# A change to a kernel

A Trainium2 kernel in Tile for eight cores. Each change is traced through the code before it is run; then its result is given, and at the end why.

## The inputs

From the reference program:

~~~python
D_MODEL = 2048
BATCH = 1
SEQ = 512
DEPTH = 1
SGU_WIDTH = D_MODEL // 2
SGU_CHUNK = 128
SGU_GROUPS = 8
SGU_GROUP_DIM = SGU_WIDTH // SGU_GROUPS
HY_WIDTH = D_MODEL // 2
HY_ORDER = 2
HY_SHORT = 3
HY_EMB = 33
HY_BANDS = (HY_EMB - 1) // 2
HY_FILTER_HIDDEN = 64
HY_DIRS = 2
HY_DECAY_TARGET = 1e-2
HY_FAST_DECAY = 0.3
HY_SLOW_DECAY = 1.5
HY_FILTER_INIT_SCALE = 0.05
N_BRANCHES = 2
D_FF = 4 * D_MODEL
IN_WIDTH = 2 * SGU_WIDTH + (HY_ORDER + 1) * HY_WIDTH + N_BRANCHES * D_MODEL
N_MOD = 6
DEEPNORM_ALPHA = (2.0 * DEPTH) ** 0.25
DEEPNORM_BETA = (8.0 * DEPTH) ** -0.25
LN_EPS = 1e-5
kernel_name = "hybrid_gmlp_hyena_deepnorm_adaln_block"
~~~

The reference program's inputs, by name, type and shape, before any split over the cores:

~~~text
x: bfloat16 [1, 512, 2048]
c: bfloat16 [1, 2048]
w_ada: bfloat16 [1, 2048, 12288]
b_ada: bfloat16 [1, 12288]
w_in: bfloat16 [1, 2048, 9216]
b_in: bfloat16 [1, 9216]
sgu_ln_g: bfloat16 [1, 1024]
sgu_ln_b: bfloat16 [1, 1024]
sgu_w: bfloat16 [1, 8, 128, 128]
sgu_b: bfloat16 [1, 8, 128]
hy_conv_w: bfloat16 [1, 3, 3072]
hy_conv_b: bfloat16 [1, 3072]
hy_w1: bfloat16 [1, 33, 64]
hy_b1: bfloat16 [1, 64]
hy_w2: bfloat16 [1, 64, 64]
hy_b2: bfloat16 [1, 64]
hy_freq: bfloat16 [1, 64]
hy_w3: bfloat16 [1, 64, 4096]
hy_skip: bfloat16 [1, 2, 1024]
w_branch_a: bfloat16 [1, 1024, 2048]
w_branch_b: bfloat16 [1, 1024, 2048]
w_o: bfloat16 [1, 2048, 2048]
b_o: bfloat16 [1, 2048]
ln1_g: bfloat16 [1, 2048]
ln1_b: bfloat16 [1, 2048]
w_m1: bfloat16 [1, 2048, 8192]
b_m1: bfloat16 [1, 8192]
w_m2: bfloat16 [1, 8192, 2048]
b_m2: bfloat16 [1, 2048]
ln2_g: bfloat16 [1, 2048]
ln2_b: bfloat16 [1, 2048]
~~~

## The kernel

This version passes the check below. Parts that the changes do not touch are left out, as marked.

~~~python
import math
from contextlib import contextmanager
import ml_dtypes
import numpy as np
import concourse.bass as bass
import concourse.tile as tile
from concourse import mybir
BF = mybir.dt.bfloat16
F32 = mybir.dt.float32
ACT = mybir.ActivationFunctionType
ALU = mybir.AluOpType
AX = mybir.AxisListType
GROUPS = [list(range(8))]
AXES = ("core_a", "core_b", "hbm")
L = 512
ALPHA = 2.0 ** 0.25
EPS = 1e-5
MAGIC = 1.5 * 2.0 ** 23
def input_shard_spec():
    return {
        "x": (None, AXES, None),
        "c": (None, AXES),
# ... lines 23 to 39 left out
def _split3(a):
    a = a.astype(np.float32)
    hi = a.astype(ml_dtypes.bfloat16)
    r = a - hi.astype(np.float32)
    mid = r.astype(ml_dtypes.bfloat16)
    lo = (r - mid.astype(np.float32)).astype(ml_dtypes.bfloat16)
    return hi, mid, lo
def _tiles(m):
    return np.ascontiguousarray(m.reshape(-1, 128, m.shape[1]).transpose(1, 0, 2))
# ... lines 49 to 75 left out
def kernel(tc, ins, outs):
    nc = tc.nc
    class Ordered:
        def __init__(self, eng, names):
            self.eng, self.names = eng, names
        def __getattr__(self, n):
            f = getattr(self.eng, n)
            if n not in self.names:
                return f
            return lambda *a, **k: tc.keep_in_program_order(f(*a, **k))
# ... lines 86 to 90 left out
    K = {n: nc.inline_tensor(a, name="const_" + n) for n, a in _constants().items()}
    I = {n: a for n, a in ins.items()}
    out = outs[0]
    dma = Ordered(nc.sync, ("dma_start",)).dma_start
    with tc.sbuf_pool(name="sb", bufs=1) as sb, tc.psum_pool(name="ps", bufs=1) as pp:
        def T(shape, dt=F32, name=None, tag=None):
            return sb.tile(list(shape), dt, name=name, tag=tag or name)
        def acc(name):
            return pp.tile([128, 512], F32, name=name, tag="acc", bufs=3)
        def ch(name):
            return pp.tile([128, 512], F32, name=name, tag="ch", bufs=3)
        turn = [0]
        def any_acc(name):
            turn[0] += 1
            return (acc, ch)[turn[0] % 2](name)
        def sm(name, shape=(128, 512), dt=F32):
            return pp.tile(list(shape), dt, name=name, tag="sm", bufs=2)
        def pinned(ins):
            seen = nc.cur_bb.bb.instructions
            at = next(i for i in range(len(seen) - 1, -1, -1) if seen[i] is ins)
            prev = next((i for i in reversed(seen[:at]) if i.engine == ins.engine), None)
            if prev is not None:
                tc.add_manual_dep(ins, prev.name, mybir.DependencyInfo(mybir.DependencyClass.NoSync, mybir.DependencyReason.DATA),
                                  reason="program order")
        @contextmanager
        def block(outs_, n, name):
            with tc.collective(replica_groups=GROUPS, shared_outs=outs_, sems=n, stream=name) as cc:
                for sig in cc.barrier_signals:
                    pinned(sig)
                yield cc
        def send(cc, i, dst, src, sync, pat, form="repeat"):
            inc = cc.remote_dma_broadcast_einops(dst, src, remote_sem=cc.sems[i], **{form: pat})
            pinned(cc.last_trigger.ins)
            cc.wait_inc(cc.sems[i], inc, acquire=[sync])
        def xchg(dst, src, pat, name):
            with block([dst], 1, name) as cc:
                send(cc, 0, dst, src, cc.shared_outs[0], pat)
# ... lines 128 to 132 left out
        def load_wada1(i):
            dma(out=wada1[:, :, i * 1024:(i + 1) * 1024], in_=wav[:, :, i * 1024:(i + 1) * 1024])
# ... lines 135 to 138 left out
        dma(out=xt[:, 0:1024], in_=I["x"][0][:, 0:1024])
# ... lines 140 to 164 left out
        KS = [2 * r + j for j in range(2) for r in range(8)]
        def load_win(k):
            dma(out=win[:, k], in_=w5[k * 128:(k + 1) * 128, 2:5, bass.ds(pid * 128, 128)])
        def load_gate(g, a, z):
            dma(out=wgt[:, g, a:z, :], in_=w4[:, g, a:z, bass.ds(pid * 256, 256)])
        def load_uv(g, a, z):
            dma(out=wuv[:, g, a:z, :], in_=wz[:, g, a:z, bass.ds(pid * 128, 128)])
        load_win(0)
        load_gate(0, 0, 2)
        w3 = T([64, 4, 128], BF, "w3", tag="a1")
        wind = T([128, 4, 128], BF, "wind", tag="a2")
        skr = T([1, 2, 128], BF, "skr")
        ct = T([128, 16384], BF, "ct")
        xz = rt[:, 8192:16384]
        xall = [xz[:, a:z].rearrange("p (r f) -> p r f", r=8) for a, z in ((0, 2048), (2048, 4096), (4096, 6144), (6144, 8192))]
        def xk(k):
            return xall[k // 4].rearrange("p r (k t) -> p k r t", t=64)[:, k % 4]
        def xf(k):
            return ct[:, k * 512:(k + 1) * 512]
        wo = ct[:, 8192:12288].rearrange("p (k c) -> p k c", c=256)
        gt = ct[:, 12288:14336].rearrange("p (n a c) -> p n a c", n=4, c=128)
        spec = ct[:, 14336:16384].rearrange("p (k i o c) -> p k i o c", k=4, i=2, o=2)
        et = T([128, 16384], BF, "et")
        kdft = et[:, 0:2048].rearrange("p (i a n f) -> p i a n f", i=2, a=2, n=2)
        fdft = et[:, 4096:6144].rearrange("p (i n f) -> p i n f", i=2, n=2)
        idft = et[:, 6144:8192].rearrange("p (i n f) -> p i n f", i=2, n=4)
        yall = [et[:, 0:4096].rearrange("p (r f) -> p r f", r=8), et[:, 8192:12288].rearrange("p (r f) -> p r f", r=8)]
        wba = et[:, 12288:14336].rearrange("p (k c) -> p k c", c=256)
        wbb = et[:, 14336:16384].rearrange("p (k c) -> p k c", c=256)
        xto = T([128, 2, 512], BF, "xto")
        pxt = [sm(f"pxt{j}", (128, 512), BF) for j in range(2)]
        def warm(n):
            p = acc("warm")
            for _ in range(n):
                pe.matmul(p[:].rearrange("p (n c) -> p n c", n=4), ones[:], ones[:].unsqueeze(1).to_broadcast([128, 4, 128]), start=True, stop=True)
        def transpose_x(j):
            for k in range(8):
                pe.transpose(pxt[j][:, k * 64:(k + 1) * 64], xt[:, (8 * j + k) * 128:(8 * j + k + 1) * 128], eye[0:64, 0:64])
# ... lines 203 to 208 left out
        pc = pp.tile([128, 2], BF, name="pc", tag="ch", bufs=3)
# ... lines 210 to 217 left out
        hl = T([64, 2, 512], BF, "hl", tag="q3")
        def sin_layer(p_in, b, nm, mid=None):
            y = T([64, 512], F32, "sy" + nm, tag=f"q{b}")
            v.tensor_scalar(y[:], p_in, fb[:, 2:3], fb[:, b:b + 1], ALU.mult, ALU.add)
            if mid:
                mid()
            n = T([64, 512], F32, "sn" + nm, tag="q2")
            v.tensor_scalar(n[:], y[:], MAGIC, MAGIC, ALU.add, ALU.subtract)
            v.tensor_tensor(y[:], y[:], n[:], ALU.subtract)
            return y
        def first_layer():
            pr0 = pp.tile([128, 4], BF, name="pr0", tag="ch", bufs=3)
            pe.transpose(pr0[0:64, 0:3], rowsf[:], eye[0:3, 0:3])
            col0 = T([64, 3], F32, "col0")
            v.tensor_copy(col0[:], pr0[0:64, 0:3])
            v.tensor_scalar(fb[:, 2:3], col0[:, 2:3], 1.0 / (2 * math.pi), None, ALU.mult)
            v.tensor_scalar(fb[:, 0:2], col0[:, 0:2], fb[:, 2:3], None, ALU.mult)
            p1 = acc("p1")
            for i in range(3):
                pe.matmul(p1[0:64, :], w1[:], feats[:, i, :], start=(i == 0), stop=(i == 2))
            return p1
        def first_sin(p1, mid):
            y1 = sin_layer(p1[0:64, :], 0, "1", mid)
            y1s.append(y1)
        y1s = []
        def second_layer():
            p2 = acc("p2")
            for i in range(2):
                pe.matmul(p2[0:64, :], w2r[:], hl[:, i, :], start=(i == 0), stop=(i == 1))
            return p2
        def modpart(lo, hi, wsl, nm, p=None, mid=None):
            n = hi - lo
            pm = p or any_acc("pm" + nm)
            for q in range(n):
                if mid and q == n // 2:
                    mid()
                for j in range(2):
                    pe.matmul(pm[:, q:q + 1], wsl(j, q), csil[:, j:j + 1], start=(j == 0), stop=(j == 1))
            part = T([128, n], F32, "mpart" + nm)
            s.copy(part[:], pm[:, 0:n])
            return part
        def modsum(al, lo, hi):
            v.tensor_reduce(mods[:, lo:hi], al.rearrange("p r f -> p f r"), AX.X, ALU.add)
            v.tensor_tensor(mods[:, lo:hi], mods[:, lo:hi], badc[:, lo:hi], ALU.add)
        pb = sm("pb", (128, 96), BF)
        badc = T([128, 96], F32, "badc")
        def bias():
            pe.transpose(pb[:], badar[:], eye[0:96, 0:96])
            v.tensor_copy(badc[:], pb[:])
            v.tensor_scalar(badc[:, 16:32], badc[:, 16:32], 1.0, None, ALU.add)
        def mpiece(h, nm, p=None, mid=None):
            return modpart(0, 16, lambda j, q: wada1[:, j, (q // 8 * 16 + 8 * h + q % 8) * 128:(q // 8 * 16 + 8 * h + q % 8 + 1) * 128], nm, p=p, mid=mid)
        mv = mods[:, 0:32].rearrange("p (s h k) -> p h s k", s=2, h=2)
        bav = badc[:, 0:32].rearrange("p (s h k) -> p h s k", s=2, h=2)
        def modsum1(h, al):
            v.tensor_reduce(mv[:, h], al[:].rearrange("p r (s k) -> p s k r", s=2), AX.X, ALU.add)
            v.tensor_tensor(mv[:, h], mv[:, h], bav[:, h], ALU.add)
        def modulate(k):
            v.tensor_scalar(xf(k).rearrange("p (r t) -> p r t", r=8), xk(k), mods[:, 16 + k:17 + k], mods[:, k:k + 1], ALU.mult, ALU.add)
        mpa = mpiece(0, "a", None, lambda: warm(1))
# ... lines 278 to 303 left out
        dma(out=fdft, in_=K["fdft"][:, :, :, :])
        load_uv(0, 0, 8)
        dma(out=idft, in_=K["idft"][:, :, :, :])
# ... lines 307 to 309 left out
        dma(out=wba, in_=I["w_branch_a"][0].rearrange("(k p) c -> p k c", p=128))
        dma(out=wbb, in_=I["w_branch_b"][0].rearrange("(k p) c -> p k c", p=128))
        wada2 = rt[:].rearrange("p (b j c) -> p b j c", b=4, j=2)
        wm1 = rt[:].rearrange("p (b k c) -> p b k c", b=4, k=16)
        l2r = T([128, 3, 256], BF, "l2r")
        def load_ada(a, z):
            for i in range(a, z):
                dma(out=wada2[:, i], in_=wav[:, :, 4096 + i * 2048:6144 + i * 2048])
        w3p = T([64, 2, 2, 128], BF, "w3p", tag="a3")
        def w3_sums():
            v.tensor_tensor(w3p[:, 0], w3[:, 0:2], w3[:, 2:4], ALU.add)
            v.tensor_tensor(w3p[:, 1], w3[:, 0:2], w3[:, 2:4], ALU.subtract)
        def filt(n):
            p = (acc if n == 2 else sm)(f"pg{n}")
            pe.matmul(p[:], h2f[:, n * 128:(n + 1) * 128], w3p[:].rearrange("h a b c -> h (a b c)"), start=True, stop=True)
            v.tensor_tensor(gt[:, n], p[:].rearrange("p (a c) -> p a c", c=128),
                            wind[:, n, :].unsqueeze(1).to_broadcast([128, 4, 128]), ALU.mult)
            if n == 0:
                v.scalar_tensor_tensor(gt[0:1, 0, 0:2, :], skr[:], 1.0 / 512.0, gt[0:1, 0, 0:2, :], ALU.mult, ALU.add)
        pacc = {g: ch(f"pin{g}") for g in (2, 3, 4)}
        pg0 = [acc(f"pgt0{j}") for j in range(2)]
        def inproj(k):
            for g in (2, 3, 4):
                pe.matmul(pacc[g][:], win[:, k, g - 2, :], xf(k), start=(k == 0), stop=(k == 15))
            for j in range(2):
                pe.matmul(pg0[j][:], wgt[:, 0, k, j * 128:(j + 1) * 128], xf(k), start=(k == 0), stop=(k == 15))
        def spectrum(kt):
            ps = [sm(f"psp{kt}{a}") for a in range(2)]
            for a in range(2):
                for ri in range(2):
                    for n in range(2):
                        pe.matmul(ps[a][:, ri * 256:(ri + 1) * 256], kdft[:, ri, a, n, kt * 128:(kt + 1) * 128],
                                  gt[:, 2 * a + n, 2 * ri:2 * ri + 2, :].rearrange("p a c -> p (a c)"), start=(n == 0), stop=(n == 1))
            se = T([128, 512], F32, f"se{kt}", tag="q3")
            s.copy(se[:], ps[0][:])
            for a, op in ((0, ALU.add), (1, ALU.subtract)):
                v.tensor_tensor(spec[:, kt + 2 * a].rearrange("p a b c -> p (a b c)"), se[:], ps[1][:], op)
# ... lines 347 to 371 left out
        mal = [T([128, 8, 16], F32, f"mal1{h}") for h in range(2)]
        xown = T([128, 8, 2, 64], BF, "xown", tag="st1")
        with block([mal[0][:], mal[1][:]] + xall, 6, "in") as cc:
# ... lines 375 to 377 left out
            def first_tiles():
                modsum1(0, mal[0])
                modulate(0)
                modulate(1)
# ... lines 382 to 391 left out
            transpose_x(1)
            s.copy(xto[:, 1, 0:256], pxt[1][:, 0:256])
            inproj(2)
            inproj(3)
            p2 = second_layer()
            mpb1 = mpiece(1, "b1", sm("pmb1"))
            y2 = sin_layer(p2[0:64, :], 1, "2")
            h2f = T([64, 512], BF, "h2f", tag="a4")
            s.activation(h2f[:], y2[:], ACT.Sin, scale=6.283185)
            send(cc, 2, mal[1][:], mpb1[:], mal[1][:], "R p f -> S p R f")
            send(cc, 3, xall[2], xto[:, 1, 0:256], xall[2], "R p f -> S p R f")
            s.copy(xto[:, 1, 256:512], pxt[1][:, 256:512])
            send(cc, 5, xall[3], xto[:, 1, 256:512], xall[3], "R p f -> S p R f")
            for k in range(4, 8):
                inproj(k)
            modsum1(1, mal[1])
            for k in range(8, 16):
                modulate(k)
        load_ada(0, 1)
        wsT = T([128, 128], BF, "wsT")
        rsr = T([1, 128], F32, "rsr", tag="vsq")
        lbr = T([1, 128], F32, "lbr")
        cola = T([128, 21], F32, "cola")
        rb = T([128, 128], F32, "rb")
        def sgu_rows(i):
            if i == 0:
                pwt = sm("pwt", (128, 128), BF)
                pe.transpose(pwt[:], sgw[:], eye[:])
                s.copy(wsT[:], pwt[:])
            elif i == 1:
                prs = sm("prs")
                pe.matmul(prs[0:1, 0:128], ones[:, 0:1], wsT[:], start=True, stop=True)
                s.copy(rsr[:], prs[0:1, 0:128])
                s.copy(lbr[:], lbrb[:])
            elif i == 2:
                prb = sm("prb")
                pe.matmul(prb[:, 0:128], lbr[:], rsr[:], start=True, stop=False)
                pe.matmul(prb[:, 0:128], ones[0:1, :], sbrb[:], start=False, stop=True)
                s.copy(rb[:], prb[:, 0:128])
            else:
                pra = sm("pra", (128, 21), BF)
                pe.transpose(pra[:], rowsa[:], eye[0:21, 0:21])
                s.copy(cola[:], pra[:])
        for i in range(8, 16):
            inproj(i)
            if i == 9:
                w3_sums()
                filt(0)
                sgu_rows(0)
            if i == 10:
                filt(1)
                sgu_rows(1)
            if i == 11:
# ... lines 445 to 459 left out
        def conv_a(g):
            s.activation(zps[g][:, 1:513], pacc[2 + g][:], ACT.Identity, bias=cola[:, 2 + g:3 + g])
            s.activation(c0s[g][:], zps[g][:, 0:512], ACT.Identity, bias=cola[:, 18 + g:19 + g], scale=cola[:, 9 + g:10 + g])
        def conv_v(g):
            zp, c0 = zps[g], c0s[g]
            v.scalar_tensor_tensor(c0[:], zp[:, 1:513], cola[:, 12 + g:13 + g], c0[:], ALU.mult, ALU.add)
            v.scalar_tensor_tensor(zc[:, g, :], zp[:, 2:514], cola[:, 15 + g:16 + g], c0[:], ALU.mult, ALU.add)
        ut = T([128, 4, 128], BF, "ut0", tag="b0")
        x1t = T([128, 4, 128], BF, "x1t", tag="b1")
        def fold(src):
            eo = T([128, 2, 256], BF, f"eo{src}", tag=("b2", "b3")[src])
            v.tensor_tensor(eo[:, 0, :], zc[:, src, 0:256], zc[:, src, 511:255:-1], ALU.add)
            v.tensor_tensor(eo[:, 1, :], zc[:, src, 0:256], zc[:, src, 511:255:-1], ALU.subtract)
            return eo
        def tok_major(src, dst, eo):
            p = sm(f"pzt{src}", (128, 512), BF)
            for n in range(4):
                pe.transpose(p[:, n * 128:(n + 1) * 128], eo[:, n // 2, n % 2 * 128:n % 2 * 128 + 128], eye[:])
            v.tensor_copy(dst[:].rearrange("p n c -> p (n c)"), p[:])
        gates = [[T([128, 512], BF, f"gate{g}{j}") for j in range(2)] for g in range(2)]
        pv = []
        def open_gate(g, j, p):
            s.activation(gates[g][j][:], p[:], ACT.Sigmoid, bias=cola[:, 5 + 2 * g + j:6 + 2 * g + j])
        def gate_steps():
            pv.append(acc("pv"))
            pe.matmul(pv[0][:].rearrange("p (n c) -> p n c", n=4), ones[0:1, :], vbr[:].unsqueeze(1).to_broadcast([1, 4, 128]),
                      start=True, stop=False, skip_group_check=True)
            for k in range(16):
                for n in range(4):
                    pe.matmul(pv[0][:, n * 128:(n + 1) * 128], xf(k)[:, n * 128:(n + 1) * 128], wuv[:, 1, k, :],
                              start=False, stop=(k == 15 and n == 3), skip_group_check=True)
                yield
            p = acc("pu")
            for k in range(16):
                pe.matmul(p[:], wuv[:, 0, k, :], xf(k), start=(k == 0), stop=(k == 15))
                if k == 15:
                    s.activation(uT[:], p[:], ACT.Gelu, bias=cola[:, 0:1])
                yield
            for j in range(2):
                p = acc(f"pgt1{j}")
                for k in range(16):
                    pe.matmul(p[:], wgt[:, 1, k, j * 128:(j + 1) * 128], xf(k), start=(k == 0), stop=(k == 15))
                    if k == 15:
                        open_gate(1, j, p)
                    yield
        steps = gate_steps()
        def fill(n):
            for _ in range(n):
                next(steps, None)
        conv_a(0)
        conv_v(0)
        eo = fold(0)
        open_gate(0, 0, pg0[0])
        conv_a(1)
        conv_a(2)
        open_gate(0, 1, pg0[1])
        uT = T([128, 512], BF, "uT", tag="a0")
        fill(13)
        tok_major(0, ut, eo)
        conv_v(1)
        eo = fold(1)
        fill(3)
        vg = T([128, 4, 128], F32, "vg", tag="q5")
        vst = T([128, 8], F32, "vst")
        vsq = T([128, 128], F32, "vsq")
        for n in range(4):
            s.activation(vg[:, n, :], pv[0][:, n * 128:(n + 1) * 128], ACT.Gelu, accum_out=vst[:, n:n + 1])
        for n in range(4):
            s.activation(vsq[:], vg[:, n, :], ACT.Square, accum_out=vst[:, 4 + n:5 + n])
        s.copy(wada2[0:1, 1:4, 0, 0:1], vst[0:1, 0:3].unsqueeze(2))
        load_ada(1, 4)
        dma(out=wo, in_=I["w_o"][0].rearrange("(k p) c -> p k c", p=128))
        vsa = T([128, 8, 8], F32, "vsa")
        with block([vsa[:], xown[:], yall[0], yall[1]], 4, "y") as cc:
            send(cc, 0, vsa[:], vst[:], vsa[:], "R p f -> S p R f")
            send(cc, 3, xown[:].rearrange("p r j t -> p r (j t)"),
                 xto[:].rearrange("p h (s q) -> p (h s) q", s=4), xown[:].rearrange("p r j t -> p r (j t)"),
                 "R p S f -> S p R f", "rearrange")
            yfs = [T([128, 4, 128], BF, f"yf{i}", tag=("b3", "a1")[i]) for i in range(2)]
            def forward(o, u):
                pf = [ch(f"pf{o}{i}") for i in range(2)]
                for i in range(2):
                    for kt in range(4):
                        for n in range(2):
                            pe.matmul(pf[i][:, kt * 128:(kt + 1) * 128], fdft[:, i, n, kt * 128:(kt + 1) * 128], u[:, 2 * i + n, :],
                                      start=(n == 0), stop=(n == 1))
                return pf
            def product(o, pf):
                uc = pf[0][:].rearrange("p (k c) -> p k c", c=128)
                us = pf[1][:].rearrange("p (k c) -> p k c", c=128)
                kr = spec[:, :, 0, o, :]
                ki = spec[:, :, 1, o, :]
                tmp = [T([128, 4, 128], BF, f"ct{i}", tag=f"q{i}") for i in range(4)]
                v.tensor_tensor(tmp[0][:], uc, kr, ALU.mult)
                v.tensor_tensor(tmp[3][:], uc, ki, ALU.mult)
                v.tensor_tensor(tmp[1][:], us, ki, ALU.mult)
                v.tensor_tensor(yfs[0][:], tmp[0][:], tmp[1][:], ALU.subtract)
                v.tensor_tensor(tmp[2][:], us, kr, ALU.mult)
                v.tensor_tensor(yfs[1][:], tmp[2][:], tmp[3][:], ALU.add)
            t2 = [T([128, 512], F32, f"cvt{i}", tag=f"z{i}") for i in range(2)]
            for i in range(2):
                pool.tensor_scalar(t2[i][:], zps[2][:, 1 + i:513 + i], cola[:, 14 + 3 * i:15 + 3 * i], None, ALU.mult)
                pool.tensor_tensor(zc[:, 2, :] if i else c0s[2][:], c0s[2][:], t2[i][:], ALU.add)
            pf = forward(0, ut)
            fill(3)
            tok_major(1, x1t, eo)
            product(0, pf)
            fill(13)
            pi = ch("pi0")
            for i in range(2):
                for n in range(2):
                    for kt in range(4):
                        c = (2 * i + n) * 128
                        pe.matmul(pi[:, c:c + 128], idft[:, i, kt, n * 128:(n + 1) * 128], yfs[i][:, kt, :], start=(kt == 0), stop=(kt == 3))
            ut1 = T([128, 4, 128], BF, "ut1", tag="b2")
            um = [T([128, 2, 256], BF, f"um{i}", tag=f"q{i}") for i in range(2)]
# ... lines 576 to 579 left out
            for i in range(2):
                v.tensor_tensor(ut1[:, 2 * i:2 * i + 2, :].rearrange("p n c -> p (n c)"), um[i][:, 0, :], um[i][:, 1, :], ALU.add)
            prw = sm("prw", (128, 16), BF)
            pe.transpose(prw[:, 0:15], rowsb[:], eye[0:15, 0:15])
            colb = T([128, 15], F32, "colb")
# ... lines 585 to 610 left out
            send(cc, 1, yall[0], ya[:], yall[0], "R p f -> S p R f")
            fill(5)
            pi = ch("pi1")
            for i in range(2):
                for kt in range(4):
                    pe.matmul(pi[:, i * 256:(i + 1) * 256], yfs[i][:, kt, :], idft[:, i, kt, :], start=(kt == 0), stop=(kt == 3))
            yb = T([128, 512], BF, "yb", tag="b4")
            di = T([128, 256], F32, "di", tag="q2")
            s.copy(di[:], pi[:, 256:512])
            sd = T([128, 2, 256], F32, "sd", tag="q3")
            v.tensor_tensor(sd[:, 0, :], pi[:, 0:256], di[:], ALU.add)
            v.tensor_tensor(sd[:, 1, :], pi[:, 0:256], di[:], ALU.subtract)
            v.tensor_tensor(yb[:, 0:256], sd[:, 0, :], zc[:, 2, 0:256], ALU.mult)
            v.tensor_tensor(yb[:, 511:255:-1], sd[:, 1, :], zc[:, 2, 511:255:-1], ALU.mult)
            send(cc, 2, yall[1], yb[:], yall[1], "R p f -> S p R f")
        fill(64)
        mpb = modpart(32, 80, lambda j, q: wada2[:, q // 16, j, q % 16 * 128:(q % 16 + 1) * 128], "b")
        malb = T([128, 8, 48], F32, "malb", tag="mal")
        mixall = ct[:, 0:8192].rearrange("p (h r j f) -> p h r j f", h=2, r=8, j=2)
        qall = T([128, 2, 8, 2, 258], BF, "qall", tag="RD")
        stall = T([8, 2, 2, 512], BF, "stall", tag="SZ")
        malg = T([128, 8, 16], F32, "malg")
        ta = T([128, 2, 512], F32, "ta", tag="RJ")
        m1v = I["w_m1"][0].rearrange("(k p) c -> p k c", p=128)
        m2v = I["w_m2"][0].rearrange("(r f p) c -> p f r c", r=8, f=8)
        wm2 = et[:].rearrange("p (f r c) -> p f r c", f=8, r=8)
        def load_wm1(c):
            for q in range(2):
                dma(out=wm1[:, c, 8 * q:8 * q + 8, :], in_=m1v[:, 8 * q:8 * q + 8, c * 256:(c + 1) * 256])
        s.copy(wm1[0:1, 0, 0:16:8, 0:1], mpb[0:1, 0:2].unsqueeze(2))
        load_wm1(0)
        def bra(h):
            hs = slice(h * 256, (h + 1) * 256)
            for j in range(2):
                p = acc(f"pa{h}{j}")
                for k in range(8):
                    pe.matmul(p[:, 0:256], wba[:, k, j * 128:(j + 1) * 128], yall[0][:, k, hs], start=(k == 0), stop=(k == 7))
                v.tensor_tensor(ta[:, j, hs], p[:, 0:256], gates[0][j][:, hs], ALU.mult)
        lng = T([128, 32], F32, "lng")
        own = T([128, 4, 2], F32, "own")
        gall = T([128, 16], F32, "gall")
        ball = T([128, 16], F32, "ball")
        gown = T([128, 2], F32, "gown")
        gbo = T([128, 2], F32, "gbo")
        with block([mixall, qall[:], stall[:], malg[:], malb[:]], 12, "mid") as cc:
            send(cc, 11, malb[:], mpb[:], malb[:], "R p f -> S p R f")
            plr = sm("plr", (128, 32), BF)
            pe.transpose(plr[:], lrow[:], eye[0:32, 0:32])
            v.tensor_copy(lng[:], plr[:])
            bra(0)
            for h in range(2):
                hs = slice(h * 256, (h + 1) * 256)
                for j in range(2):
                    mix = T([128, 256], BF, f"mix{h}{j}", tag=f"b{2 * h + j}")
                    p = ch(f"pbh{h}{j}")
                    for k in range(8):
                        pe.matmul(p[:, 0:256], wbb[:, k, j * 128:(j + 1) * 128], yall[1][:, k, hs], start=(k == 0), stop=(k == 7))
                    tb = T([128, 256], F32, f"tb{j}", tag=("a2", "a4")[j])
                    v.tensor_tensor(tb[:], p[:, 0:256], gates[1][j][:, hs], ALU.mult)
                    v.tensor_tensor(mix[:], tb[:], ta[:, j, hs], ALU.add)
                    send(cc, 2 * h + j, mixall[:, h, :, j, :], mix[:], mixall[:, h, :, j, :], "R p f -> S p R f")
                if h:
                    v.tensor_copy(wm1[0:1, 1, 0:16:8, 0:1], mix[0:1, 0:2].unsqueeze(2))
                    load_wm1(1)
                if h == 0:
                    bra(1)
            modsum(malb[:], 32, 80)
            for i in range(3):
                v.tensor_copy(own[:, i, :], mods[:, bass.ds(pidv * 2 + (32 + 16 * i), 2)])
            v.tensor_tensor(gbo[:], own[:, 0, :], colb[:, 1:3], ALU.mult)
            xb = [T([128, 512], F32, f"xb{j}", tag=f"q{2 + j}") for j in range(2)]
            for j in range(2):
                v.tensor_scalar(xb[j][:].rearrange("p (r t) -> p r t", t=64), xown[:, :, j, :], ALPHA, gbo[:, j:j + 1], ALU.mult, ALU.add)
            v.scalar_tensor_tensor(gown[:], own[:, 2, :], 1.0, colb[:, 3:5], ALU.add, ALU.mult)
            v.scalar_tensor_tensor(gall[:], mods[:, 64:80], 1.0, lng[:, 0:16], ALU.add, ALU.mult)
            v.scalar_tensor_tensor(ball[:], mods[:, 64:80], 1.0, lng[:, 16:32], ALU.add, ALU.mult)
            v.tensor_tensor(ball[:], ball[:], mods[:, 48:64], ALU.add)
            qf = qall[:, 0].rearrange("p r j f -> p (r j) f")
            v.tensor_copy(qf[:, :, 256], gall[:])
            v.tensor_copy(qf[:, :, 257], ball[:])
            r1 = T([128, 2, 512], F32, "r1", tag="RJ")
            rbf = T([128, 2, 512], BF, "rbf", tag="q4")
            rsq = T([128, 2, 512], BF, "rsq", tag="q5")
            def project(h, j):
                hs = slice(h * 256, (h + 1) * 256)
                q = T([128, 256], BF, f"qs{h}{j}", tag=("b4", "a3", "b2", "b3")[2 * h + j])
                p = any_acc(f"po{h}{j}")
                for i, k in enumerate(KS):
                    pe.matmul(p[:, 0:256], wo[:, k, j * 128:(j + 1) * 128], mixall[:, h, k // 2, k % 2, :], start=(i == 0), stop=(i == 15))
                v.scalar_tensor_tensor(r1[:, j, hs], p[:, 0:256], own[:, 0, j:j + 1], xb[j][:, hs], ALU.mult, ALU.add)
                s.activation(q[:], r1[:, j, hs], ACT.Copy, scale=gown[:, j:j + 1])
                v.tensor_copy(rbf[:, j, hs], r1[:, j, hs])
                s.activation(rsq[:, j, hs], r1[:, j, hs], ACT.Square)
                send(cc, 4 + 2 * h + j, qall[:, h, :, j, 0:256], q[:], qall[:, h, :, j, :], "R p f -> S p R f")
                if h == 1:
                    c = 2 + j
                    if j == 0:
                        v.tensor_copy(wm1[0:1, c, 0:16:8, 0:1], q[0:1, 0:2].unsqueeze(2))
                    if j == 0:
                        load_wm1(c)
            def sums(h):
                hs = slice(h * 256, (h + 1) * 256)
                pst = sm(f"pst{h}")
                for i, t in ((0, rbf), (1, rsq)):
                    for j in range(2):
                        pe.matmul(pst[0:1, i * 256:(i + 1) * 256], ones[:, 0:1], t[:, j, hs], start=(j == 0), stop=(j == 1))
                st = T([1, 2, 512], BF, f"st{h}", tag=("z1", "st1")[h])
                v.tensor_copy(st[:, 0, :], pst[0:1, :])
                v.tensor_tensor(st[:, 1, :], pst[0:1, :], st[:, 0, :], ALU.subtract)
                send(cc, 8 + h, stall[:, h], st[:], stall[:, h], "R p a f -> S (R p) a f")
            project(0, 0)
            project(0, 1)
            project(1, 0)
            sums(0)
            project(1, 1)
            mpg = modpart(80, 96, lambda j, q: wada2[:, 3, j, q * 128:(q + 1) * 128], "g")
            load_wm1(3)
            for j, n in enumerate(("ln2_g", "ln2_b", "b_m2")):
                dma(out=l2r[:, j, :], in_=I[n][:, :].to_broadcast([128, 256]))
            abr = T([128, 256], BF, "abr", tag="z1")
            dma(out=abr[:], in_=I["ln1_b"][:, bass.ds(pid * 256, 256)].to_broadcast([128, 256]))
            send(cc, 10, malg[:], mpg[:], malg[:], "R p f -> S p R f")
            def up(h, f):
                n = 258 if h == 0 else 256
                p = any_acc(f"pm1{h}{f}")
                for i, k in enumerate(KS):
                    pe.matmul(p[:, 0:n], wm1[:, f // 2, k, f % 2 * 128:f % 2 * 128 + 128], qall[:, h, k // 2, k % 2, 0:n],
                              start=(i == 0), stop=(i == 15))
                return p
# ... lines 740 to 742 left out
        std = T([128, 512], F32, "std", tag="z2")
        var = T([128, 512], F32, "var", tag="q0")
        gb = T([128, 8, 2], F32, "gb")
        rst2 = T([128, 4], F32, "rst2")
        rst = T([128, 4], F32, "rst")
        fall0 = T([128, 8, 8, 256], BF, "fall0", tag="RB")
        fall = [fall0[:], ct[:].rearrange("p (f r c) -> p f r c", f=8, r=8)]
        ftb = T([128, 4, 256], BF, "ftb", tag="q1")
        def stats(h):
            hs = slice(h * 256, (h + 1) * 256)
            ps = sm(f"pstb{h}")
            for i in range(2):
                pe.matmul(ps[:], ones[0:8, :], stall[:, h, i, :], start=(i == 0), stop=(i == 1))
            v.tensor_scalar(mub[:, hs], ps[:, 0:256], 1.0 / 2048.0, None, ALU.mult)
            v.tensor_tensor(var[:, hs], mub[:, hs], mub[:, hs], ALU.mult)
            v.scalar_tensor_tensor(var[:, hs], ps[:, 256:512], 1.0 / 2048.0, var[:, hs], ALU.mult, ALU.subtract)
            v.tensor_scalar(var[:, hs], var[:, hs], EPS, None, ALU.add)
            s.activation(std[:, hs], var[:, hs], ACT.Sqrt)
        def tok_scale(h):
            hs = slice(h * 256, (h + 1) * 256)
            pr2 = sm(f"pr2{h}")
            for n in range(2):
                for q in range(2):
# ... lines 766 to 782 left out
        def g2_diag():
            v.tensor_scalar(lg[:], colb[:, 3:5], ALPHA, None, ALU.mult)
            for j in range(2):
                v.tensor_scalar(dg[:, j, :], eye[:], own[:, 3, j:j + 1], None, ALU.mult)
            v.tensor_copy(dgh[:, 0], dg[:])
            v.tensor_tensor(dgh[:, 1], dg[:], dgh[:, 0], ALU.subtract)
        def g2_rows():
            pg2 = sm("pg2")
            for i in range(2):
                pe.matmul(pg2[:, 0:256], ones[:], dgh[:, i].rearrange("p j c -> p (j c)"), start=(i == 0), stop=(i == 1))
            v.tensor_copy(g2b[:], pg2[:, 0:256])
            v.tensor_tensor(gbm2[:], g2b[:], l2r[:, 2, :], ALU.mult)
            v.scalar_tensor_tensor(gbm2[:], abr[:], ALPHA, gbm2[:], ALU.mult, ALU.add)
        def residual(h, j):
            hs = slice(h * 256, (h + 1) * 256)
            v.tensor_tensor(r1[:, j, hs], r1[:, j, hs], mub[:, hs], ALU.subtract)
            v.tensor_scalar(x1[:, j, hs], r1[:, j, hs], lg[:, j:j + 1], None, ALU.mult)
        sall = [T([128, 8, 4 if n == 3 else 2], F32, f"sall{n}") for n in range(4)]
        with block(fall + [sall[0][:]], 17, "ffn") as cc:
            for h in range(2):
                hs = slice(h * 256, (h + 1) * 256)
                for f in range(8):
                    p = pm[h, f] if (h, f) in pm else up(h, f)
                    if f == 0:
                        pm[h, 1] = up(h, 1)
# ... lines 808 to 812 left out
                    a = T([128, 256], F32, f"fa{f % 2}", tag=("a2", "a4")[f % 2])
                    v.scalar_tensor_tensor(a[:], mub[:, hs], gb[:, f, 0:1], p[:, 0:256], ALU.mult, ALU.add)
                    v.scalar_tensor_tensor(a[:], std[:, hs], gb[:, f, 1:2], a[:], ALU.mult, ALU.add)
                    ft = T([128, 256], BF, f"ft{f}", tag=("b4", "a3", "b0", "b1")[f])[:] if f < 4 else ftb[:, f - 4, :]
                    if h == 0:
                        v.tensor_copy(wm2[0:1, f, 0, 0:1], a[0:1, 0:1])
                        dma(out=wm2[:, f], in_=m2v[:, f])
                    s.activation(a[:], a[:], ACT.Relu)
                    s.activation(ft, a[:], ACT.Square)
                    send(cc, 8 * h + f, fall[h][:, f], ft, fall[h][:, f], "R p f -> S p R f")
                    if f == 3 and h == 0:
                        modsum(malg[:], 80, 96)
                        v.tensor_copy(own[:, 3, :], mods[:, bass.ds(pidv * 2 + 80, 2)])
                    if f == 4 and h == 0:
                        g2_diag()
                    if f == 7:
                        tok_scale(h)
                    if f == 2 and h == 1:
                        g2_rows()
                    if f in (5, 6):
                        residual(h, f - 5)
            base = T([128, 4, 256], F32, "base", tag="RJ")
            oall = T([128, 4, 8, 256], BF, "oall", tag="RD")
            def down(n):
                p = any_acc(f"pm2{n}")
                fo = fall[n // 2][:, :, :, (n % 2) * 128:(n % 2) * 128 + 128]
                r2 = T([128, 256], F32, f"r2_{n % 2}", tag=("gate10", "a0")[n % 2])
                parts = 2 if n == 3 else 1
                w = 256 // parts
                s2 = T([128, 2, parts], F32, f"s2_{n}")
                r2s = T([128, 256], F32, f"r2s{n % 2}", tag=("gate11", "a1")[n % 2])
                for q in range(parts):
                    cs = slice(q * w, (q + 1) * w)
                    if q:
                        p = any_acc(f"pm2{n}h")
                    for f in range(8):
                        for r in range(8):
                            pe.matmul(p[:, cs], fo[:, f, r, :], wm2[:, f, r, cs], start=(f == 0 and r == 0), stop=(f == 7 and r == 7))
                        if n == 0 and f < 4:
                            px = sm(f"px1{f}", (128, 256), BF)
                            for j in range(2):
                                pe.transpose(px[:, j * 128:(j + 1) * 128], x1[:, j, f * 128:(f + 1) * 128], eye[:])
                            v.scalar_tensor_tensor(base[:, f, :], px[:], rst[:, f:f + 1], gbm2[:], ALU.mult, ALU.add)
                    v.scalar_tensor_tensor(r2[:, cs], p[:, cs], rst2[:, n:n + 1], g2b[:, cs], ALU.mult, ALU.mult)
                    v.tensor_tensor(r2[:, cs], r2[:, cs], base[:, n, cs], ALU.add)
                    v.tensor_reduce(s2[:, 0, q:q + 1], r2[:, cs], AX.X, ALU.add)
                    s.activation(r2s[:, cs], r2[:, cs], ACT.Square, scale=2048.0 ** -0.5, accum_out=s2[:, 1, q:q + 1])
                return r2, s2[:].rearrange("p a b -> p (a b)")
            def norm(n, r2):
                m2 = T([128, 2], F32, f"m2_{n % 2}")
                mu = T([128, 1], F32, f"mu_{n % 2}")
                rs = T([128, 1], F32, f"rs_{n % 2}")
                rs2 = T([128, 1], F32, f"rt_{n % 2}")
                parts = 2 if n == 3 else 1
                v.tensor_reduce(m2[:], sall[n][:].rearrange("p r (a b) -> p a r b", a=2), AX.XY, ALU.add)
                v.scalar_tensor_tensor(rs[:, 0:1], m2[:, 0:1], 1.0 / 2048.0 ** 2, m2[:, 0:1], ALU.mult, ALU.mult)
                v.tensor_scalar(mu[:], m2[:, 0:1], 1.0 / 2048.0, None, ALU.mult)
                v.scalar_tensor_tensor(rs[:, 0:1], m2[:, 1:2], EPS, rs[:, 0:1], ALU.add, ALU.subtract)
                s.activation(rs[:], rs[:], ACT.Sqrt)
                v.scalar_tensor_tensor(r2[:], r2[:], mu[:], l2r[:, 0, :], ALU.subtract, ALU.mult)
                v.reciprocal(rs2[:], rs[:])
                yo = T([128, 256], BF, f"yo{n % 2}", tag=f"b{2 + n % 2}")
                v.scalar_tensor_tensor(yo[:], r2[:], rs2[:], l2r[:, 1, :], ALU.mult, ALU.add)
                return yo
            r2, s2 = down(0)
            send(cc, 16, sall[0][:], s2, sall[0][:], "R p f -> S p R f")
            yo = norm(0, r2)
        with block([oall[:]] + [sall[n][:] for n in range(1, 4)], 11, "out") as cc:
            for n in range(4):
                if n:
                    r2, s2 = down(n)
                    send(cc, n, sall[n][:], s2, sall[n][:], "R p f -> S p R f")
                    yo = norm(n, r2)
                for h in range(1 if n < 3 else 4):
                    ps = slice(0, 128) if n < 3 else slice(32 * h, 32 * h + 32)
                    send(cc, 4 + n + h, oall[ps, n], yo[ps, :], oall[ps, n], "R p f -> S p R f")
                for h in range(1 if n < 3 else 4):
                    ps = slice(0, 128) if n < 3 else slice(32 * h, 32 * h + 32)
                    dma(out=out[0][n * 128 + ps.start:n * 128 + ps.stop, :], in_=oall[ps, n].rearrange("p r c -> p (r c)"))
~~~

## The check

Each version is built for the chip and then run in the instruction-level simulator with its race detector on. The run must end, and the outputs must be finite and agree with the reference within bounds. A version can fail by a data race, a semaphore race, a deadlock, NaN or inf, wrong values, a read of memory that it has not written, or a refusal by the build. The simulator fills memory that was never written with NaN and refuses most reads of bytes that still belong to an earlier tile. Tile gives a tile its slot at its first write; tiles of one tag take their slots in the order in which the code first writes them, while other ready work may be reordered; a deadlock over slots is found when the kernel is built. The race detector takes semaphore waits and drains, with what follows from them, as order. Queue order serves between TensorE's matmuls and transposes, except in the row-tile case below; on another engine it does not order a compute instruction's write after an earlier compute instruction's read, whatever the distance. It also counts as data races, when nothing orders them, two engines on one PSUM bank and 32-partition quadrant, reads included; two matmuls from different row tiles of one tiling mode into one bank and quadrant; and two Pool instructions in which different Q7 cores both read or both write the same 16 partitions, the cores being counted from each operand's start partition. A wait on an engine's compute instruction covers its earlier compute instructions. Most reads of SBUF or PSUM bytes last written under another tensor's name are refused, padding included.

## Change 1, to the kernel above

~~~diff
--- before.py
+++ after.py
@@ -174,14 +174,14 @@
         w3 = T([64, 4, 128], BF, "w3", tag="a1")
         wind = T([128, 4, 128], BF, "wind", tag="a2")
         skr = T([1, 2, 128], BF, "skr")
-        ct = T([128, 16384], BF, "ct")
+        ct = T([128, 16512], BF, "ct")
         xz = rt[:, 8192:16384]
         xall = [xz[:, a:z].rearrange("p (r f) -> p r f", r=8) for a, z in ((0, 2048), (2048, 4096), (4096, 6144), (6144, 8192))]
         def xk(k):
             return xall[k // 4].rearrange("p r (k t) -> p k r t", t=64)[:, k % 4]
         def xf(k):
             return ct[:, k * 512:(k + 1) * 512]
-        wo = ct[:, 8192:12288].rearrange("p (k c) -> p k c", c=256)
+        wo = ct[:, 8320:12416].rearrange("p (k c) -> p k c", c=256)
         gt = ct[:, 12288:14336].rearrange("p (n a c) -> p n a c", n=4, c=128)
         spec = ct[:, 14336:16384].rearrange("p (k i o c) -> p k i o c", k=4, i=2, o=2)
         et = T([128, 16384], BF, "et")
@@ -405,7 +405,10 @@
             for k in range(4, 8):
                 inproj(k)
             modsum1(1, mal[1])
-            for k in range(8, 16):
+            for k in range(8, 12):
+                modulate(k)
+            w3_sums()
+            for k in range(12, 16):
                 modulate(k)
         load_ada(0, 1)
         wsT = T([128, 128], BF, "wsT")
@@ -435,7 +438,6 @@
         for i in range(8, 16):
             inproj(i)
             if i == 9:
-                w3_sums()
                 filt(0)
                 sgu_rows(0)
             if i == 10:
@@ -489,11 +491,13 @@
                     pe.matmul(pv[0][:, n * 128:(n + 1) * 128], xf(k)[:, n * 128:(n + 1) * 128], wuv[:, 1, k, :],
                               start=False, stop=(k == 15 and n == 3), skip_group_check=True)
                 yield
-            p = acc("pu")
+            p = sm("pu")
             for k in range(16):
                 pe.matmul(p[:], wuv[:, 0, k, :], xf(k), start=(k == 0), stop=(k == 15))
                 if k == 15:
                     s.activation(uT[:], p[:], ACT.Gelu, bias=cola[:, 0:1])
+                    open_gate(0, 0, pg0[0])
+                    open_gate(0, 1, pg0[1])
                 yield
             for j in range(2):
                 p = acc(f"pgt1{j}")
@@ -509,10 +513,8 @@
         conv_a(0)
         conv_v(0)
         eo = fold(0)
-        open_gate(0, 0, pg0[0])
         conv_a(1)
         conv_a(2)
-        open_gate(0, 1, pg0[1])
         uT = T([128, 512], BF, "uT", tag="a0")
         fill(13)
         tok_major(0, ut, eo)
@@ -526,11 +528,10 @@
             s.activation(vg[:, n, :], pv[0][:, n * 128:(n + 1) * 128], ACT.Gelu, accum_out=vst[:, n:n + 1])
         for n in range(4):
             s.activation(vsq[:], vg[:, n, :], ACT.Square, accum_out=vst[:, 4 + n:5 + n])
-        s.copy(wada2[0:1, 1:4, 0, 0:1], vst[0:1, 0:3].unsqueeze(2))
-        load_ada(1, 4)
-        dma(out=wo, in_=I["w_o"][0].rearrange("(k p) c -> p k c", p=128))
         vsa = T([128, 8, 8], F32, "vsa")
-        with block([vsa[:], xown[:], yall[0], yall[1]], 4, "y") as cc:
+        mixall = T([128, 2, 8, 2, 256], BF, "mixall", tag="RD")
+        malb = T([128, 8, 48], F32, "malb", tag="mal")
+        with block([vsa[:], xown[:], yall[0], yall[1], mixall[:], malb[:]], 9, "y") as cc:
             send(cc, 0, vsa[:], vst[:], vsa[:], "R p f -> S p R f")
             send(cc, 3, xown[:].rearrange("p r j t -> p r (j t)"),
                  xto[:].rearrange("p h (s q) -> p (h s) q", s=4), xown[:].rearrange("p r j t -> p r (j t)"),
@@ -564,6 +565,8 @@
             fill(3)
             tok_major(1, x1t, eo)
             product(0, pf)
+            v.tensor_copy(wada2[0:1, 1:4, 0, 0:1], yfs[1][0:1, 0, 0:3].unsqueeze(2))
+            load_ada(1, 4)
             fill(13)
             pi = ch("pi0")
             for i in range(2):
@@ -623,37 +626,36 @@
             v.tensor_tensor(yb[:, 0:256], sd[:, 0, :], zc[:, 2, 0:256], ALU.mult)
             v.tensor_tensor(yb[:, 511:255:-1], sd[:, 1, :], zc[:, 2, 511:255:-1], ALU.mult)
             send(cc, 2, yall[1], yb[:], yall[1], "R p f -> S p R f")
-        fill(64)
-        mpb = modpart(32, 80, lambda j, q: wada2[:, q // 16, j, q % 16 * 128:(q % 16 + 1) * 128], "b")
-        malb = T([128, 8, 48], F32, "malb", tag="mal")
-        mixall = ct[:, 0:8192].rearrange("p (h r j f) -> p h r j f", h=2, r=8, j=2)
-        qall = T([128, 2, 8, 2, 258], BF, "qall", tag="RD")
-        stall = T([8, 2, 2, 512], BF, "stall", tag="SZ")
-        malg = T([128, 8, 16], F32, "malg")
-        ta = T([128, 2, 512], F32, "ta", tag="RJ")
-        m1v = I["w_m1"][0].rearrange("(k p) c -> p k c", p=128)
-        m2v = I["w_m2"][0].rearrange("(r f p) c -> p f r c", r=8, f=8)
-        wm2 = et[:].rearrange("p (f r c) -> p f r c", f=8, r=8)
-        def load_wm1(c):
-            for q in range(2):
-                dma(out=wm1[:, c, 8 * q:8 * q + 8, :], in_=m1v[:, 8 * q:8 * q + 8, c * 256:(c + 1) * 256])
-        s.copy(wm1[0:1, 0, 0:16:8, 0:1], mpb[0:1, 0:2].unsqueeze(2))
-        load_wm1(0)
-        def bra(h):
-            hs = slice(h * 256, (h + 1) * 256)
-            for j in range(2):
-                p = acc(f"pa{h}{j}")
-                for k in range(8):
-                    pe.matmul(p[:, 0:256], wba[:, k, j * 128:(j + 1) * 128], yall[0][:, k, hs], start=(k == 0), stop=(k == 7))
-                v.tensor_tensor(ta[:, j, hs], p[:, 0:256], gates[0][j][:, hs], ALU.mult)
-        lng = T([128, 32], F32, "lng")
-        own = T([128, 4, 2], F32, "own")
-        gall = T([128, 16], F32, "gall")
-        ball = T([128, 16], F32, "ball")
-        gown = T([128, 2], F32, "gown")
-        gbo = T([128, 2], F32, "gbo")
-        with block([mixall, qall[:], stall[:], malg[:], malb[:]], 12, "mid") as cc:
-            send(cc, 11, malb[:], mpb[:], malb[:], "R p f -> S p R f")
+            v.tensor_copy(wo[0:1, 0, 0:1], yb[0:1, 0:1])
+            dma(out=wo, in_=I["w_o"][0].rearrange("(k p) c -> p k c", p=128))
+            fill(64)
+            mpb = modpart(32, 80, lambda j, q: wada2[:, q // 16, j, q % 16 * 128:(q % 16 + 1) * 128], "b")
+            qall = ct[:, 0:8256].rearrange("p (h r j f) -> p h r j f", h=2, r=8, j=2)
+            stall = T([8, 2, 2, 512], BF, "stall", tag="SZ")
+            malg = T([128, 8, 16], F32, "malg")
+            ta = T([128, 2, 512], F32, "ta", tag="RJ")
+            m1v = I["w_m1"][0].rearrange("(k p) c -> p k c", p=128)
+            m2v = I["w_m2"][0].rearrange("(r f p) c -> p f r c", r=8, f=8)
+            wm2 = et[:].rearrange("p (f r c) -> p f r c", f=8, r=8)
+            def load_wm1(c):
+                for q in range(2):
+                    dma(out=wm1[:, c, 8 * q:8 * q + 8, :], in_=m1v[:, 8 * q:8 * q + 8, c * 256:(c + 1) * 256])
+            s.copy(wm1[0:1, 0, 0:16:8, 0:1], mpb[0:1, 0:2].unsqueeze(2))
+            load_wm1(0)
+            def bra(h):
+                hs = slice(h * 256, (h + 1) * 256)
+                for j in range(2):
+                    p = acc(f"pa{h}{j}")
+                    for k in range(8):
+                        pe.matmul(p[:, 0:256], wba[:, k, j * 128:(j + 1) * 128], yall[0][:, k, hs], start=(k == 0), stop=(k == 7))
+                    v.tensor_tensor(ta[:, j, hs], p[:, 0:256], gates[0][j][:, hs], ALU.mult)
+            lng = T([128, 32], F32, "lng")
+            own = T([128, 4, 2], F32, "own")
+            gall = T([128, 16], F32, "gall")
+            ball = T([128, 16], F32, "ball")
+            gown = T([128, 2], F32, "gown")
+            gbo = T([128, 2], F32, "gbo")
+            send(cc, 8, malb[:], mpb[:], malb[:], "R p f -> S p R f")
             plr = sm("plr", (128, 32), BF)
             pe.transpose(plr[:], lrow[:], eye[0:32, 0:32])
             v.tensor_copy(lng[:], plr[:])
@@ -668,12 +670,13 @@
                     tb = T([128, 256], F32, f"tb{j}", tag=("a2", "a4")[j])
                     v.tensor_tensor(tb[:], p[:, 0:256], gates[1][j][:, hs], ALU.mult)
                     v.tensor_tensor(mix[:], tb[:], ta[:, j, hs], ALU.add)
-                    send(cc, 2 * h + j, mixall[:, h, :, j, :], mix[:], mixall[:, h, :, j, :], "R p f -> S p R f")
+                    send(cc, 4 + 2 * h + j, mixall[:, h, :, j, :], mix[:], mixall[:, h, :, j, :], "R p f -> S p R f")
                 if h:
                     v.tensor_copy(wm1[0:1, 1, 0:16:8, 0:1], mix[0:1, 0:2].unsqueeze(2))
                     load_wm1(1)
                 if h == 0:
                     bra(1)
+        with block([qall[:], stall[:], malg[:]], 7, "mid") as cc:
             modsum(malb[:], 32, 80)
             for i in range(3):
                 v.tensor_copy(own[:, i, :], mods[:, bass.ds(pidv * 2 + (32 + 16 * i), 2)])
@@ -701,7 +704,7 @@
                 s.activation(q[:], r1[:, j, hs], ACT.Copy, scale=gown[:, j:j + 1])
                 v.tensor_copy(rbf[:, j, hs], r1[:, j, hs])
                 s.activation(rsq[:, j, hs], r1[:, j, hs], ACT.Square)
-                send(cc, 4 + 2 * h + j, qall[:, h, :, j, 0:256], q[:], qall[:, h, :, j, :], "R p f -> S p R f")
+                send(cc, 2 * h + j, qall[:, h, :, j, 0:256], q[:], qall[:, h, :, j, :], "R p f -> S p R f")
                 if h == 1:
                     c = 2 + j
                     if j == 0:
@@ -717,7 +720,7 @@
                 st = T([1, 2, 512], BF, f"st{h}", tag=("z1", "st1")[h])
                 v.tensor_copy(st[:, 0, :], pst[0:1, :])
                 v.tensor_tensor(st[:, 1, :], pst[0:1, :], st[:, 0, :], ALU.subtract)
-                send(cc, 8 + h, stall[:, h], st[:], stall[:, h], "R p a f -> S (R p) a f")
+                send(cc, 4 + h, stall[:, h], st[:], stall[:, h], "R p a f -> S (R p) a f")
             project(0, 0)
             project(0, 1)
             project(1, 0)
@@ -729,7 +732,7 @@
                 dma(out=l2r[:, j, :], in_=I[n][:, :].to_broadcast([128, 256]))
             abr = T([128, 256], BF, "abr", tag="z1")
             dma(out=abr[:], in_=I["ln1_b"][:, bass.ds(pid * 256, 256)].to_broadcast([128, 256]))
-            send(cc, 10, malg[:], mpg[:], malg[:], "R p f -> S p R f")
+            send(cc, 6, malg[:], mpg[:], malg[:], "R p f -> S p R f")
             def up(h, f):
                 n = 258 if h == 0 else 256
                 p = any_acc(f"pm1{h}{f}")
@@ -746,7 +749,9 @@
         rst2 = T([128, 4], F32, "rst2")
         rst = T([128, 4], F32, "rst")
         fall0 = T([128, 8, 8, 256], BF, "fall0", tag="RB")
-        fall = [fall0[:], ct[:].rearrange("p (f r c) -> p f r c", f=8, r=8)]
+        fall1 = T([128, 4, 8, 256], BF, "fall1", tag="RD")
+        fall2 = ct[:, 8320:16512].rearrange("p (f r c) -> p f r c", f=4, r=8)
+        fall = [[fall0[:, f] for f in range(8)], [fall1[:, f] for f in range(4)] + [fall2[:, f] for f in range(4)]]
         ftb = T([128, 4, 256], BF, "ftb", tag="q1")
         def stats(h):
             hs = slice(h * 256, (h + 1) * 256)
@@ -798,7 +803,7 @@
             v.tensor_tensor(r1[:, j, hs], r1[:, j, hs], mub[:, hs], ALU.subtract)
             v.tensor_scalar(x1[:, j, hs], r1[:, j, hs], lg[:, j:j + 1], None, ALU.mult)
         sall = [T([128, 8, 4 if n == 3 else 2], F32, f"sall{n}") for n in range(4)]
-        with block(fall + [sall[0][:]], 17, "ffn") as cc:
+        with block([fall0[:], fall1[:], fall2, sall[0][:]], 17, "ffn") as cc:
             for h in range(2):
                 hs = slice(h * 256, (h + 1) * 256)
                 for f in range(8):
@@ -819,7 +824,7 @@
                         dma(out=wm2[:, f], in_=m2v[:, f])
                     s.activation(a[:], a[:], ACT.Relu)
                     s.activation(ft, a[:], ACT.Square)
-                    send(cc, 8 * h + f, fall[h][:, f], ft, fall[h][:, f], "R p f -> S p R f")
+                    send(cc, 8 * h + f, fall[h][f], ft, fall[h][f], "R p f -> S p R f")
                     if f == 3 and h == 0:
                         modsum(malg[:], 80, 96)
                         v.tensor_copy(own[:, 3, :], mods[:, bass.ds(pidv * 2 + 80, 2)])
@@ -832,10 +837,10 @@
                     if f in (5, 6):
                         residual(h, f - 5)
             base = T([128, 4, 256], F32, "base", tag="RJ")
-            oall = T([128, 4, 8, 256], BF, "oall", tag="RD")
+            oall = ct[:, 0:8192].rearrange("p (n r c) -> p n r c", n=4, r=8)
             def down(n):
                 p = any_acc(f"pm2{n}")
-                fo = fall[n // 2][:, :, :, (n % 2) * 128:(n % 2) * 128 + 128]
+                fo = [a[:, :, (n % 2) * 128:(n % 2) * 128 + 128] for a in fall[n // 2]]
                 r2 = T([128, 256], F32, f"r2_{n % 2}", tag=("gate10", "a0")[n % 2])
                 parts = 2 if n == 3 else 1
                 w = 256 // parts
@@ -847,7 +852,7 @@
                         p = any_acc(f"pm2{n}h")
                     for f in range(8):
                         for r in range(8):
-                            pe.matmul(p[:, cs], fo[:, f, r, :], wm2[:, f, r, cs], start=(f == 0 and r == 0), stop=(f == 7 and r == 7))
+                            pe.matmul(p[:, cs], fo[f][:, r, :], wm2[:, f, r, cs], start=(f == 0 and r == 0), stop=(f == 7 and r == 7))
                         if n == 0 and f < 4:
                             px = sm(f"px1{f}", (128, 256), BF)
                             for j in range(2):
@@ -877,7 +882,7 @@
             r2, s2 = down(0)
             send(cc, 16, sall[0][:], s2, sall[0][:], "R p f -> S p R f")
             yo = norm(0, r2)
-        with block([oall[:]] + [sall[n][:] for n in range(1, 4)], 11, "out") as cc:
+        with block([oall] + [sall[n][:] for n in range(1, 4)], 11, "out") as cc:
             for n in range(4):
                 if n:
                     r2, s2 = down(n)
~~~

### Trace

1. Hunks in order.
 - `ct` grows 16384→16512 columns; `wo` moves to 8320:12416.
 - `w3_sums()` moves from `i == 9` to between `modulate(11)` and `modulate(12)`; it touches tags a1 and a3.
 - `pu` moves from tag acc to sm. Both `open_gate(0, j)` calls move into the generator after the Gelu.
 - The `wada2` marker and `load_ada(1, 4)` move after `product(0, pf)`; the `wo` load moves after `yb`, with a new marker.
 - Block "y" gains `mixall` (new tile, tag RD) and `malb`, with 9 semaphores.
 - The branch products move into "y". `qall` becomes `ct[:, 0:8256]`. "mid" has 7 semaphores.
 - `fall` becomes lists over `fall0`, `fall1` (tag RD) and `fall2` (`ct[:, 8320:16512]`). `oall` becomes `ct[:, 0:8192]`; `down` indexes `fo[f]`.

2. Sizes. `qall` has 2·8·2·258 = 8256 columns, exactly 0:8256. `wo` has 16·256 = 4096, exactly 8320:12416. `fall2` has 4·8·256 = 8192, exactly 8320:16512. `oall` has 4·8·256 = 8192. `mixall` has 2·8·2·256 = 8192 and `fall1` 8192, so 16384 bytes in RD where `qall` took 16512. `ct` gains 256 bytes per partition. The growth is small and the total cannot be formed from the printed lines.

3. Does `wo` overwrite live bytes of `gt`? `gt` begins at 12288, so `wo[:, 15]`, columns 12160:12416, covers `gt[:, 0, 0, :]`. The printed readers of `gt` are the matmuls in `spectrum`, and `product` reads only `spec`, from 14336. The spectrum calls lie in left-out lines, but `product(0, pf)` needs all four kt of `spec`, so they come before it, and the `wo` load is coded after `product(0)`. The write and the reads are of one tile, `ct`, so the dependency is tracked. The marker `v.tensor_copy(wo[0:1, 0, 0:1], yb[0:1, 0:1])` has shape [1,1] on both sides, bf16 in SBUF, and `yb` is written just above. `wo` is next read in `project`, after its DMA under the name `ct`. Closed.

4. Does `w3_sums` read or overwrite something too early? It reads `w3`, loaded by a DMA in the left-out part, and writes `w3p` in tag a3. `filt(0)` still reads `w3p` later, at `i == 9`. `h2f` is in a4 and untouched. Only the Vector position changes. No prior holder of a3 is printed, and the lines do not show a reader of one afterwards. Nothing printed makes the earlier write wait on something later.

5. Slots for `pu`. sm has two. First writes after the spectra: `pzt0` at `tok_major(0)`, then `pu`, then `pzt1`. Generator steps: `fill(13)` and `fill(3)` give the 16 pv steps; inside "y", `fill(3)` gives pu k=0..2, and `fill(13)` k=3..15. While `pu` is open, only `pzt1` enters sm and takes the slot of `pzt0`, whose release is the copy in `tok_major(0)`. `prw` follows, taking the slot of `pzt1`. No cycle.

6. Slots in acc. `pg0[0]`, `pg0[1]` and `pv` hold three until pu k=15. Does anything need a fourth before the gates open? The printed acc users in between are none: `pf` and `pi0` are ch. `pgt10` is first written after step 32, with `pv` already read by the four Gelus and `open_gate(0, 0, ...)` already run at step 32. `pgt11` follows. `gates[0]` is written at step 32 and read in `bra`, much later. `uT` exists before the first fill. Closed.

7. The `wada2` marker: destination `wada2[0:1, 1:4, 0, 0:1]` is [1,3,1]; source `yfs[1][0:1, 0, 0:3].unsqueeze(2)` is [1,3,1]. `yfs[1]` is written by the last line of `product(0)`. Columns 8192:16384 of `rt` were `xall`, last read by `modulate(15)`, before "y". The loads of the blocks that `modpart(32, 80)` reads end before it by the tracked write-to-read edge. Closed.

8. Semaphore indices. "y": vsa 0, ya 1, yb 2, xown 3, mix 4+2h+j = 4..7, malb 8; nine, each once. "mid": qall 2h+j = 0..3, stall 4 and 5, malg 6; seven. "ffn": 8h+f = 0..15, and 16. "out": n, with 4..10 for the output pieces; eleven including the unused 0. No index is used twice.

9. Can a peer write `mixall` before it is free here? It is in `shared_outs` of "y", whose barrier signals are pinned, so the ready signal stands for RD being released. The earlier RD tile is in the left-out lines. If its readers were `wgt` or `wuv`, the signal would be asked for before fills that come later in the code; the printed lines do not say, and `wada1`, at 2·4096 columns read last by `mpiece(1, ...)` inside "in", would also fit 16384 bytes. No failure follows. `malb` in tag mal has the same limit.

10. Is `qall` written by peers while `xf` is still read here? `qall` covers `xf(0..15)`. The last readers are the pgt1 matmuls, all issued by `fill(64)` inside "y". "mid", with `qall[:]` in its list, opens after that, so its signals come after those reads. The local writes `qf[:, :, 256]` and 257 lie in "mid" too, and are tracked in `ct`. Columns 256:258 for h=1 hold old bytes of `ct`, but `up(1, f)` reads `0:256` only. Closed.

11. Mix reads. `project` reads `mixall[:, h, k // 2, k % 2, :]`, all 16 (r, j) pairs; sends 4..7 fill every pair and acquire the same slice. `yall[0]` and `yall[1]` are read in the same block as their sends; each send's `wait_inc` acquires that slice, and `bra` is coded after it. The new nesting therefore needs no block exit. `modsum(malb[:], ...)` comes after send 8's acquire.

12. Does "ffn" disturb `qall`, which `up(1, 7)` still reads? `fall2` starts at 8320, past 8256. It covers `wo` and `spec`, whose last readers, `project` and the second convolution, are before "ffn". `fall1` follows `mixall` in RD, whose last reader is `project(1, 1)`. `oall` lies in the columns of `qall`, and "out" opens after every `up` and after `down(0)`. `down(2)` and `down(3)` read `fall1` and `fall2`, disjoint from `oall`. `wm1` sits in `rt`. Closed.

13. Shapes: `fall[h][f]` is [128,8,256]; `fo[f][:, r, :]` is [128,128]; `oall[ps, n]` is [.,8,256]. For n=2 and n=3, f=0..3 come from `fall1` and 4..7 from `fall2`, as sent. The tok_scale lines are partly left out and not guessed at.

14. Weighing. No fault follows from the printed lines. The riskiest new access is the peers' write into `qall` over the `xf` tiles, closed by `with block([qall[:], stall[:], malg[:]], 7, "mid")` standing after `fill(64)`. The remaining risk is a slot cycle over RD, whose former holder is unprinted. The forecast is that the version passes.

Verdict before the run: it passes the check (chance of passing: 73 in 100).

### Result

The version passed the check.

## Why change 1 passed

A near version failed with a data race:

~~~text
concourse.bass_interp.WorkerRaceCondition: Worker process crashed during simulation: 1 (exit code 1), 2 (exit code 1), 3 (exit code -15), 5 (exit code 1), 6 (exit code 1), 7 (exit code 1), 8 (exit code 1)
Worker 1 raised bass_rust.RaceCondition: Multi-core race on ct_133: prior op issued by core 0, current op issued by core 4 (detected on core 0)
WRITE(ct_133) without proper synchronization with prior op READ(ct_133) which is core 0 PE instruction #1543, but this WRITE is only synchronized with core 0 PE instructions through #1341.
[cut]
~~~

From that version to this one (the hunks that bear on the fault; 3 others are left out):

~~~diff
--- before.py
+++ after.py
@@ -175,5 +175,5 @@
         wind = T([128, 4, 128], BF, "wind", tag="a2")
         skr = T([1, 2, 128], BF, "skr")
-        ct = T([128, 16384], BF, "ct")
+        ct = T([128, 16512], BF, "ct")
         xz = rt[:, 8192:16384]
         xall = [xz[:, a:z].rearrange("p (r f) -> p r f", r=8) for a, z in ((0, 2048), (2048, 4096), (4096, 6144), (6144, 8192))]
@@ -750,5 +750,7 @@
         rst = T([128, 4], F32, "rst")
         fall0 = T([128, 8, 8, 256], BF, "fall0", tag="RB")
-        fall = [fall0[:], ct[:].rearrange("p (f r c) -> p f r c", f=8, r=8)]
+        fall1 = T([128, 4, 8, 256], BF, "fall1", tag="RD")
+        fall2 = ct[:, 8320:16512].rearrange("p (f r c) -> p f r c", f=4, r=8)
+        fall = [[fall0[:, f] for f in range(8)], [fall1[:, f] for f in range(4)] + [fall2[:, f] for f in range(4)]]
         ftb = T([128, 4, 256], BF, "ftb", tag="q1")
         def stats(h):
@@ -802,5 +804,5 @@
             v.tensor_scalar(x1[:, j, hs], r1[:, j, hs], lg[:, j:j + 1], None, ALU.mult)
         sall = [T([128, 8, 4 if n == 3 else 2], F32, f"sall{n}") for n in range(4)]
-        with block(fall + [sall[0][:]], 17, "ffn") as cc:
+        with block([fall0[:], fall1[:], fall2, sall[0][:]], 17, "ffn") as cc:
             for h in range(2):
                 hs = slice(h * 256, (h + 1) * 256)
@@ -823,5 +825,5 @@
                     s.activation(a[:], a[:], ACT.Relu)
                     s.activation(ft, a[:], ACT.Square)
-                    send(cc, 8 * h + f, fall[h][:, f], ft, fall[h][:, f], "R p f -> S p R f")
+                    send(cc, 8 * h + f, fall[h][f], ft, fall[h][f], "R p f -> S p R f")
                     if f == 3 and h == 0:
                         modsum(malg[:], 80, 96)
~~~

The easiest place to break was `qall`'s new home, `ct[:, 0:8256]`. `up(h, f)` still reads it inside the "ffn" block, and that block also receives pushes from the peers.

In the near version the second-half destination was `ct[:].rearrange("p (f r c) -> p f r c", f=8, r=8)`, all 16384 columns. Slice f starts at f·2048, so slices 0 to 4 overlap `qall`.

The opening ready signal covers only work before the block. The `wait_inc` in each `send` does not help: it holds this core's later accesses of the acquired slice, and it does not delay a peer's write for reads that this core has still to finish. A core ahead may push its h = 1 slices while another still multiplies from `qall`. The message fits this: it reports a write to `ct_133` by core 4, ordered with core 0's PE only through #1341, against a PE read at #1543. The message does not name the read. Among the printed lines, `up` over `qall` is the only PE read of `ct` in that block that no push has to precede.

In this version `fall2 = ct[:, 8320:16512]` begins past 8256, and the other four slices go to `fall1` in tag RD. Its former tile `mixall` is read last in `project(1, 1)`, before "ffn". `wo` and `spec` under `fall2` are also read last before it.

The deciding rule comes from the message: a peer's write must be synchronized with the receiver's earlier read. In the kernel before the change, `qall` was its own tile in RD, apart from `ct`.

What the overwrite would do on a chip is not run.

The trace in hindsight. The forecast was right. Step 12 decided it: "`fall2` starts at 8320, past 8256", with `mixall` last read in `project(1, 1)`. Step 14 ranked the write over the `xf` tiles riskiest, yet the near version broke at the access step 12 had closed.

Step 3 is false in "The printed readers of `gt` are the matmuls in `spectrum`": `filt(0)` also reads `gt[0:1, 0, 0:2, :]`, harmlessly early.

Step 7 examined only columns 8192:16384 of `rt`; `load_ada(1, 4)` also fills 4096:8192, of which no earlier use is printed. Step 9 on RD and step 4 on a3 rested on left-out lines. Step 5's slot for `prw` was a guess. Step 6 is false in "hold three until pu k=15": the four Gelus before "y" are the last readers of `pv`, so its slot is free earlier, which only helps. In which fill `pgt10` is first written rests on left-out lines, which may hold other fills. The pass settles, for this check, that no slot cycle or race follows from them.

To carry over. When a buffer read inside a collective block is moved into a tile that also serves as that block's remote destination, compare the column ranges: reads after the block opens are not covered by its ready signal.
